# A change to a kernel

A Trainium2 kernel in Tile. Each change is traced through the code before it is run; then its result is given, and at the end why.

## The inputs

From the reference program:

~~~python
D_MODEL = 1024
BATCH = 1
SEQ = 512
DEPTH = 1
CTX_LEN = 256
GRID_W = 64
CHUNK = 128
RET_HEADS = 4
RET_DK = 256
RET_DV = 256
RET_W = RET_HEADS * RET_DK
ML_HEADS = 4
ML_DK = 256
ML_DV = 256
ML_W = ML_HEADS * ML_DK
CONV_W = 3
N_ML_GATES = 4 * ML_HEADS
N_GROUPS = 4
EXP_PER_GROUP = 8
N_EXPERTS = N_GROUPS * EXP_PER_GROUP
TOP_K = 2
D_EXPERT = 512
MOE_BLOCK = 128
DN_ALPHA = (2 * DEPTH) ** 0.25
DN_BETA = (8 * DEPTH) ** -0.25
ROPE_BASE = 10000.0
LN_EPS = 1e-5
NEG_INF = -1e30
IN_SIZES = [RET_W, RET_W, RET_W, RET_W, ML_W, ML_W, ML_W, ML_W, N_ML_GATES, D_MODEL, D_MODEL]
IN_COLS = int(sum(IN_SIZES))
IN_SPLITS = np.cumsum(IN_SIZES)[:-1].tolist()
kernel_name = "hybrid_retention_mlstm_hmoe_dit"
F32 = jnp.float32
_first_inputs = setup_inputs
_narrow_inputs = setup_inputs
~~~

The reference program's inputs, by name, type and shape:

~~~text
x: float32 [1, 512, 1024]
c: float32 [1, 1024]
ctx: float32 [1, 256, 1024]
c_ctx: float32 [1024]
w_ada: float32 [1, 1024, 6144]
b_ada: float32 [1, 6144]
w_in: float32 [1, 1024, 10256]
b_mgate: float32 [1, 16]
ml_conv_w: float32 [1, 3, 2048]
ml_conv_b: float32 [1, 2048]
ret_decay_logit: float32 [1, 2, 4]
w_ret_branch: float32 [1, 1024, 1024]
w_ml_branch: float32 [1, 1024, 1024]
w_out: float32 [1, 1024, 1024]
ln1_g: float32 [1, 1024]
ln1_b: float32 [1, 1024]
w_rg: float32 [1, 1024, 4]
b_rg: float32 [1, 4]
w_re: float32 [1, 1024, 32]
b_re: float32 [1, 32]
w_e1: float32 [1, 32, 1024, 512]
w_e3: float32 [1, 32, 1024, 512]
w_e2: float32 [1, 32, 512, 1024]
ln2_g: float32 [1, 1024]
ln2_b: float32 [1, 1024]
~~~

## The kernel

This version passes the check below. Parts that the changes do not touch are left out, as marked.

~~~python
from contextlib import ExitStack
import numpy as np
import concourse.bass as bass
import concourse.tile as tile
from concourse import mybir
F32 = mybir.dt.float32
F32R = mybir.dt.float32r
BF = mybir.dt.bfloat16
I32 = mybir.dt.int32
AF = mybir.ActivationFunctionType
OP = mybir.AluOpType
AX = mybir.AxisListType
PSUM = bass.MemoryType.PSUM
DRAM = bass.MemoryType.DRAM
P = 128
D = 1024
T = 512
TC = 256
NK = 8
# ... lines 20 to 23 left out
YB = 3
# ... lines 25 to 45 left out
        np.eye(P, dtype=f),
# ... lines 47 to 54 left out
def build(tc, I, out, dbg=None):
    nc = tc.nc
    V, S, G, PE, SP = nc.vector, nc.scalar, nc.gpsimd, nc.tensor, nc.sync
# ... lines 58 to 61 left out
    def f32(t):
        return t.bitcast(F32) if t.dtype == F32R else t
# ... lines 64 to 72 left out
    SP.dma_start(small, I["small"][:, 0:192])
    ident = small[:, 0:128]
    iota = small[:, 128:192]
    w_in = I["w_in"][0]
# ... lines 77 to 81 left out
        V.tensor_scalar(b, v.bitcast(I32), 1, None, op0=OP.logical_shift_right)
# ... lines 83 to 103 left out
        V.tensor_scalar(z, e, 2.0, None, op0=OP.add)
# ... lines 105 to 111 left out
        V.scalar_tensor_tensor(w, w, 1.0, z, op0=OP.add, op1=OP.mult)
        V.tensor_scalar(z, x, 0.0, None, op0=OP.min)
# ... lines 114 to 134 left out
    pj = stg.enter_context(tc.tile_pool(name="pj", bufs=2, space=PSUM))
    pq = ES()
    pac = pq.enter_context(tc.tile_pool(name="pac", bufs=4, space=PSUM))
# ... lines 138 to 167 left out
    ahead = ready.append
# ... lines 169 to 186 left out
    sp0 = st.enter_context(tc.tile_pool(name="s0", bufs=1))
    sw = st.enter_context(tc.tile_pool(name="sw", bufs=2))
    sps = st.enter_context(tc.tile_pool(name="sps", bufs=1, space=PSUM))
    def columns(name, h):
        c = COL[name] + 256 * h
        return w_in[:, c:c + 256]
    crow = sp0.tile([16, P], F32, name="crow")
    SP.dma_start(crow[0:8, :], I["c"][0].rearrange("(j p) -> j p", p=P))
    SP.dma_start(crow[8:16, :], I["c_ctx"].rearrange("(j p) -> j p", p=P))
    xt = {}
    def row_load(i, src):
        t = sw.tile([P, 2, D], F32, tag="xt", name="xt")
        SP.dma_start(t, src.rearrange("(i p) d -> p i d", p=P))
        xt[i], xt[i + 1] = t[:, 0, :], t[:, 1, :]
    row_load(2, I["x"][0, 0:256])
    row_load(4, I["x"][0, 256:512])
    wada, brow, raws = {}, {}, []
# ... lines 204 to 214 stand in the diff
    V.memset(ones32, 1.0)
    cst = sp0.tile([P, NK, 32], F32, name="cst")
    csg = sp0.tile([P, 16], F32, name="csg")
    xs = sp0.tile([P, 6, 2], F32, name="xs")
    rstd = sp0.tile([P, 6], F32, name="rstd")
    xn = sp0.tile([P, NK, 6 * P], F32, name="xn")
    mod = sp0.tile([P, 16, 2], F32, name="mod")
    scp = sp0.tile([P, NK, 2], F32, name="scp")
    def row_norm(tiles):
        for i in tiles:
            bn = sw.tile([P, 2, 6], F32, tag="bn", name="bn")
            for k in range(2):
                V.bn_stats(bn[:, k, :], xt[i][:, k * 512:(k + 1) * 512])
            V.bn_aggr(xs[:, i, :], bn.rearrange("p a b -> p (a b)"))
        a, b = tiles[0], tiles[-1] + 1
        V.tensor_copy(rstd[:, a:b], rsqrt(sw, xs[:, a:b, 1], [P, b - a], EPS, tag=f"rs{b - a}"))
        for i in tiles:
            V.tensor_scalar(xt[i], xt[i], xs[:, i, 0:1], rstd[:, i:i + 1], op0=OP.subtract, op1=OP.mult)
    def row_turn(tiles):
        a, b = tiles[0], tiles[1] + 1
        for j in range(0, NK, 2):
            px = pj.tile([P, 2, 2, P], F32, tag="pj", name="px")
            for jj in range(2):
                for i in range(2):
                    PE.transpose(px[:, jj, i, :], xt[tiles[i]][:, (j + jj) * P:(j + jj + 1) * P], ident)
            S.activation(xn[:, j:j + 2, a * P:b * P], px.rearrange("p j i t -> p j (i t)"), AF.Copy)
    def modulation(n):
        w = wada[n]
        pm = sps.tile([P, 512], F32, tag="pm", name="pm")
        for j in range(NK):
# ... lines 245 to 251 stand in the diff
            PE.transpose(pt[:, k * P:(k + 1) * P], part[:, k * P:(k + 1) * P], ident)
        V.tensor_reduce(mod[:, 4 * n:4 * n + 4, :], pt.rearrange("p (t g r) -> p t r g", t=4, g=4)[:, :, 0:2, :],
                        axis=AX.X, op=OP.add)
        if n >= 2:
            V.tensor_scalar(scp[:, 4 * n - 8:4 * n - 4, :], mod[:, 4 * n:4 * n + 4, :], 1.0, None, op0=OP.add)
    def modulated(v, js):
        dst, lo, hi = ((u_lat, 256, 768), (u_ctx, 0, 256))[v]
        rest = []
        for j in js:
# ... lines 261 to 267 stand in the diff
    first = [[pac.tile([P, T], F32, tag="acc", name="ps_q") for b in range(2)] for a in range(2)]
    EN = mybir.EngineType
    with tc.manual_schedule(engines={EN.PE, EN.DVE, EN.Activation}):
        pc = sps.tile([P, 512], F32, tag="pt", name="pc")[:, 0:16]
        PE.transpose(pc, crow, ident[0:16, 0:16])
        S.activation(csg, pc, AF.Tanh, scale=0.5)
        V.scalar_tensor_tensor(csg, csg, 1.0, pc, op0=OP.add, op1=OP.mult)
        V.tensor_scalar(cs, csg, 0.5, None, op0=OP.mult)
# ... lines 276 to 284 stand in the diff
        modulated(0, range(4))
        ws.append(piece_parts(raws[1], True))
        row_norm((0, 1))
        for a in range(2):
# ... lines 289 to 303 stand in the diff
        with ES() as es:
            gp = es.enter_context(tc.tile_pool(name="gp", bufs=1, side="right"))
            cum = gp.tile([P, 256], F32, name="cum")
            SP.dma_start(cum, I["small"][:, 384:640])
            graw = gp.tile([P, NK, 16], F32, name="graw")
            SP.dma_start(graw, w_in[:, COL["mg"]:COL["mg"] + 16].rearrange("(j p) f -> p j f", p=P))
            gw = [gp.tile([P, NK, 16], F32R, name=f"gw{s}") for s in range(2)]
            split(gw, graw, lambda a: a)
            bg = gp.tile([16, 1], F32, name="bg")
            SP.dma_start(bg, I["b_mgate"][0].rearrange("(p o) -> p o", o=1))
            rows16 = gp.tile([16, 768], F32, name="rows16")
            ps = pj.tile([16, T], F32, tag="pj", name="ps_gl")
            feat(ps, gw, lambda a: a, u_lat)
            S.activation(rows16[:, 256:768], ps, AF.Identity, bias=bg)
            ps = pj.tile([16, TC], F32, tag="pj", name="ps_gc")
            feat(ps, gw, lambda a: a, u_ctx)
            S.activation(rows16[:, 0:256], ps, AF.Identity, bias=bg)
            yield
            ps = pj.tile([P, 6, 16], F32, tag="pj", name="ps_gt")
# ... lines 323 to 337 left out
            for d in range(2):
                c = slice(4 * d, 4 * d + 4)
                ps = pj.tile([P, 6, 4], F32, tag="pj", name="ps_b")
# ... lines 341 to 346 left out
            for lo, n in ((0, 2), (2, 4)):
                ps = pj.tile([8, n, P], F32, tag="pj", name="ps_a")
# ... lines 349 to 355 left out
            scan = V.tensor_tensor_scan
            scan(MF, A8, zero, 0.0, op0=OP.max, op1=OP.max)
            scan(MB[:, 255::-1], A8[:, 255::-1], zero[:, 0:256], 0.0, op0=OP.max, op1=OP.max)
            V.tensor_copy(MB[:, 768:769], MB[:, 0:1])
            scan(MB[:, 767:255:-1], A8[:, 767:255:-1], zero[:, 0:512], MB[:, 768:769], op0=OP.max, op1=OP.max)
            V.tensor_scalar(neg[0], MF[:, 256:768], -1.0, None, op0=OP.mult)
            V.tensor_scalar(neg[1], MB[:, 257:769], -1.0, None, op0=OP.mult)
            yield
            ps = pj.tile([P, 4, 2, 8], F32, tag="pj", name="ps_m")
            for i in range(4):
                for d in range(2):
                    PE.transpose(ps[:, i, d, :], neg[d][:, i * P:(i + 1) * P], ident[0:8, 0:8])
            for d in range(2):
                c = slice(4 * d, 4 * d + 4)
                V.tensor_sub(emT[:, :, c], ps[:, :, d, c], B[:, 2:6, c])
            S.activation(emT, emT, AF.Exp)
    st.close()
# ... lines 373 to 380 stand in the diff
    v = [qkv.tile([P, 6, 258], F32R, name=f"v{s}") for s in range(2)]
    G.memset(f32(v[0][:, :, 256:257]), 1.0)
    G.memset(f32(v[0][:, :, 257:258]), 0.0)
    G.memset(f32(v[1][:, :, 256:258]), 0.0)
    def split(dst, src, sl):
        S.activation(sl(dst[0]), src, AF.Copy)
        V.tensor_sub(sl(dst[1]), src, f32(sl(dst[0])))
    def values(name, h):
        w = wcol(name, h)
        for pair in range(3):
            yield
            ps = pj.tile([P, 2, 256], F32, tag="pj", name="ps_v")
            for s in range(2):
                if pair == 0:
                    tok(ps[:, s, :], w, u_ctx, s)
                else:
                    tok(ps[:, s, :], w, u_lat, 2 * pair - 2 + s)
            split(v, ps, lambda a: a[:, 2 * pair:2 * pair + 2, 0:256])
    def gate_tok(name, h, dst, silu):
        w = wcol(name, h)
        for pair in range(2):
            yield
            ps = pj.tile([P, 2, 256], F32, tag="pj", name="ps_g")
            for s in range(2):
                yield
                tok(ps[:, s, :], w, u_lat, 2 * pair + s)
            d = dst[:, 2 * pair:2 * pair + 2, :]
            S.activation(d, ps, AF.Tanh, scale=0.5)
            if silu:
                V.scalar_tensor_tensor(d, d, 1.0, ps, op0=OP.add, op1=OP.mult)
            else:
                V.tensor_scalar(d, d, 1.0, None, op0=OP.add)
    def gate_feat(g, n):
        w = wcol("gr" if g == 0 else "gm", n)
        for c in range(2):
            yield
            ps = pj.tile([P, T], F32, tag="pj", name="ps_t")
            feat(ps, w, lambda a: a[:, c * P:(c + 1) * P], u_lat)
            tg = att.tile([P, T], F32, tag="tg", name="tg")
# ... lines 420 to 429 stand in the diff
            if alive:
                alive = next(b, 0) is None
        drain(b)
    def finish(branch, h, qh, hs, gate, eps, silu):
        st_ = att.tile([P, 2, 2], F32, tag="st", name="st")
        for s in range(2):
            bn = att.tile([P, 6], F32, tag="bn", name="bn")
            V.bn_stats(bn, hs[s])
            V.bn_aggr(st_[:, s, :], bn)
        rs = rsqrt(att, st_[:, :, 1], [P, 2], eps, scale=0.5, tag="rs")
        hn = finp.tile([P, 2, 256], F32, tag="hn", name="hn")
# ... lines 441 to 453 stand in the diff
        rt = finp.tile([P, 2, 256], F32, tag="rt", name="rt")
        S.activation(rt, pt, AF.Copy)
        SP.dma_start(br_d[branch][256 * h:256 * h + 256, 256 * qh:256 * qh + 256].rearrange("(c p) t -> p c t", p=P), rt)
    def scores(kt, qh):
        ps = pst.tile([P, 256], F32, tag="ps_s", name="ps_s")
        for c in range(2):
            mm3(ps, [x[:, c, kt * P:(kt + 1) * P] for x in k], [x[:, c, qh * 256:(qh + 1) * 256] for x in q], c == 0, c == 1)
        return ps
    mrs = ES()
    def mod_rows():
        mw = mrs.enter_context(tc.tile_pool(name="mw", bufs=2, side="right"))
        for n in range(4):
            acc = mw.tile([P, D], F32, tag="macc", name="macc", bufs=1)
            G.memset(acc, 0.0)
            SP.dma_start(acc[0:1, :], I["b_ada"][0:1, (n + 2) * D:(n + 3) * D])
            for j in range(NK):
                w = mw.tile([P, D], F32, tag="mw", name="mw")
                SP.dma_start(w, I["w_ada"][0, j * P:(j + 1) * P, (n + 2) * D:(n + 3) * D])
                S.activation(w, w, AF.Copy, scale=cs[:, j:j + 1])
                G.tensor_add(acc, acc, w)
                yield
            row = mw.tile([1, D], F32, tag="mrow", name="mrow_", bufs=1)
            for c in range(2):
                ps = pj.tile([P, 512], F32, tag="pj", name="ps_m")
                PE.matmul(ps, onesf, acc[:, c * 512:(c + 1) * 512], start=True, stop=True)
# ... lines 479 to 486 stand in the diff
    SP.dma_start(dpos, I["dist"][0])
    dneg = rp.tile([P, 1152], F32, name="dneg")
    SP.dma_start(dneg, I["dist"][1])
    def decay(h):
        e = rp.tile([P, 896 + 640], F32, tag="dec", name="dec")
        t = rp.tile([P, 896], F32, tag="dect", name="dect")
        f, b = lg[:, h:h + 1], lgn[:, h:h + 1]
        S.activation(e[:, 0:896], dpos[:, 0:896], AF.Exp, scale=f)
        S.activation(t, dneg[:, 256:1152], AF.Exp, scale=b)
        G.tensor_mul(e[:, 0:896], e[:, 0:896], t)
        S.activation(e[:, 896:], dpos[:, 512:1152], AF.Exp, scale=f)
        S.activation(t[:, 0:640], dneg[:, 0:640], AF.Exp, scale=b)
        G.tensor_add(e[:, 896:], e[:, 896:], t[:, 0:640])
        return e
    def rotate(dst, off, w, pss=()):
        pss = list(pss)
        for b in range(len(pss), 2):
            yield
            ps = pac.tile([P, T], F32, tag="acc", name="ps_q")
            feat(ps, w, rot_cols(b), u_lat)
            pss.append(ps)
        t1 = r2.tile([P, 2, T], F32, tag="rt1", name="rt1", bufs=1)
        t2 = r2.tile([P, 2, T], F32, tag="rt2", name="rt2", bufs=1)
# ... lines 510 to 515 left out
        split(dst, t1, lambda a: a[:, :, off:off + T])
    def ret_qkv(h, w, dec):
        yield from rotate(q, 0, w, () if h else first[0])
        w = wcol("rk", h, True) if h else ws[1]
        dec.append(decay(h))
        yield from rotate(k, TC, w, () if h else first[1])
        yield
        ps = pj.tile([P, 2, TC], F32, tag="pj", name="ps_k")
# ... lines 524 to 527 left out
    def ret_att(h, dec, gate):
        units = [(qh, kt) for qh in range(2) for kt in range(6)]
        pend = {}
        acc = None
        def front(n):
            qh, kt = units[n]
            ps = scores(kt, qh)
            if kt < 2:
                o = 896 + qh * 256 - kt * P + P
            else:
                o = qh * 256 - (kt - 2) * P + 384
            a = r2.tile([P, 256], F32, tag="a", name="a")
            V.tensor_mul(a, ps, dec[:, o:o + 256])
            hl = [r2.tile([P, 256], F32R, tag=f"a{s}", name=f"a{s}", bufs=3) for s in range(2)]
# ... lines 542 to 546 left out
        for n, (qh, kt) in enumerate(units):
# ... lines 548 to 550 left out
            if n == 8:
                flush()
            if kt == 0:
                acc = pac.tile([P, 2, 256], F32, tag="acc", name="acc")
            hl = pend.pop(n)
            for s in range(2):
                sl = slice(s * P, (s + 1) * P)
                PE.matmul(acc[:, s, :], hl[0][:, sl], v[0][:, kt, 0:256], start=(kt == 0 and s == 0), stop=False)
                PE.matmul(acc[:, s, :], hl[0][:, sl], v[1][:, kt, 0:256], start=False, stop=False)
                PE.matmul(acc[:, s, :], hl[1][:, sl], v[0][:, kt, 0:256], start=False, stop=(kt == 5 and s == 1))
            if kt == 5:
                finish(0, h, qh, [acc[:, 0, :], acc[:, 1, :]], gate, 256.0 * EPS, True)
    nxt = ws[0]
    for h in range(H):
        dec = []
        drain(ret_qkv(h, nxt, dec))
        gate = att.tile([P, 4, 256], F32, tag="gate", name="gate", bufs=1)
# ... lines 568 to 574 left out
        nxt = ready.pop()
        if h == 0:
            mod_step, fill_step = mod_rows(), y_fill()
    drain(mod_step)
    drain(fill_step)
    mrs.close()
    rt_s.close()
    ml_s = ES()
    mp = ml_s.enter_context(tc.tile_pool(name="mp", bufs=1))
    m2 = ml_s.enter_context(tc.tile_pool(name="m2", bufs=2))
    pen = mp.tile([P, 512], F32, name="pen")
    SP.dma_start(pen, I["pen"])
    cw = mp.tile([P, 16, 4], F32, name="cw")
    for j in range(3):
        SP.dma_start(cw[:, :, j:j + 1], I["ml_conv_w"][0, j].rearrange("(f p o) -> p f o", p=P, o=1))
    SP.dma_start(cw[:, :, 3:4], I["ml_conv_b"][0].rearrange("(f p o) -> p f o", p=P, o=1))
    V.tensor_scalar(cw[:, 0:8, :], cw[:, 0:8, :], 0.5, None, op0=OP.mult)
    V.tensor_scalar(cw[:, 8:16, :], cw[:, 8:16, :], 0.5 / 16, None, op0=OP.mult)
    def conv_silu(ps, n, f, dst, c, off):
# ... lines 594 to 599 left out
        V.scalar_tensor_tensor(y, t, 1.0, y, op0=OP.add, op1=OP.mult)
        split(dst, y, lambda a: a[:, c, off:off + n])
    def ml_qkv(h, w):
        for c in range(2):
            yield
            ps = pj.tile([P, T], F32, tag="pj", name="ps_q")
            feat(ps, w, lambda a: a[:, c * P:(c + 1) * P], u_lat)
            conv_silu(ps, T, 2 * h + c, q, c, 0)
        w = wcol("mk", h)
        for c in range(2):
            yield
            ps = pj.tile([P, T], F32, tag="pj", name="ps_k")
            feat(ps, w, lambda a: a[:, c * P:(c + 1) * P], u_lat)
            conv_silu(ps, T, 8 + 2 * h + c, k, c, TC)
        for c in range(2):
            yield
            ps = pj.tile([P, TC], F32, tag="pj", name="ps_k")
            feat(ps, w, lambda a: a[:, c * P:(c + 1) * P], u_ctx)
            conv_silu(ps, TC, 8 + 2 * h + c, k, c, 0)
        yield from values("mv", h)
    def neg_rows(h):
        nm = m2.tile([P, 2, T], F32, tag="nm", name="nm", bufs=1)
        for d in range(2):
            r = 4 * d + h
            ps = pj.tile([P, T], F32, tag="pj", name="ps_n")
# ... lines 625 to 627 left out
    def ml_att(h, nm, gate):
        units = [(qh, kt) for qh in range(2) for kt in range(6)]
        pend = {}
        def span(d, qh, kt):
            if kt < 2:
                return 0, 256, None
            r = kt - 2 - 2 * qh
# ... lines 635 to 641 left out
        def front(n):
            qh, kt = units[n]
            ps = scores(kt, qh)
            res = []
            for d in range(2):
                sp_ = span(d, qh, kt)
                if sp_ is None:
                    res.append(None)
# ... lines 650 to 652 left out
                nmv = nm[:, d, qh * 256 + lo:qh * 256 + hi]
# ... lines 654 to 664 left out
                res.append((hl, lo, hi))
# ... lines 666 to 669 left out
        acc = None
        for n, (qh, kt) in enumerate(units):
# ... lines 672 to 674 left out
            if n == 8:
                flush()
            if kt == 0:
                acc = [[pac.tile([P, 258], F32, tag="acc", name="acc") for s in range(2)] for d in range(2)]
            res = pend.pop(n)
            for d in range(2):
# ... lines 681 to 683 left out
                for s in range(2):
# ... lines 685 to 687 left out
                    last = kt == 2 + 2 * qh + s if d == 0 else kt == 5
                    PE.matmul(acc[d][s], hl[0][:, sl], v[0][:, kt, :], start=(kt == 0), stop=False)
                    PE.matmul(acc[d][s], hl[0][:, sl], v[1][:, kt, :], start=False, stop=False)
                    PE.matmul(acc[d][s], hl[1][:, sl], v[0][:, kt, :], start=False, stop=last)
            if kt == 5:
                hs = []
                for s in range(2):
                    qt = 2 * qh + s
                    rd = m2.tile([P, 2], F32, tag="rd", name="rd")
                    for d in range(2):
                        den = acc[d][s][:, 256:257]
                        V.tensor_scalar(rd[:, d:d + 1], den, -1.0, emT[:, qt, 4 * d + h:4 * d + h + 1],
                                        op0=OP.mult, op1=OP.max)
                        V.tensor_max(rd[:, d:d + 1], den, rd[:, d:d + 1])
                    V.reciprocal(rd, rd)
                    hh = m2.tile([P, 256], F32, tag="hh", name="hh")
                    S.activation(hh, acc[0][s][:, 0:256], AF.Copy, scale=rd[:, 0:1])
                    V.scalar_tensor_tensor(hh, acc[1][s][:, 0:256], rd[:, 1:2], hh, op0=OP.mult, op1=OP.add)
                    hs.append(hh)
                finish(1, h, qh, hs, gate, EPS, False)
    b2 = ES()
    def branch_in(pool, brw, b):
        raw = brw.tile([P, NK, T], F32, tag="brw", name="brw")
        for j in range(0, NK, 2):
            SP.dma_start(raw[:, j:j + 2, :], br_d[b][j * P:(j + 2) * P, :].rearrange("(j p) t -> p j t", p=P))
        hl = [pool.tile([P, NK, T], F32R, name=f"b{b}{s}") for s in range(2)]
        for j in range(NK):
            split(hl, raw[:, j, :], lambda a: a[:, j, :])
# ... lines 716 to 722 stand in the diff
            yield from gate_feat(1, h)
            if h + 1 < H:
                ahead(wcol("mq", h + 1))
                return
            w = piece(I["w_ret_branch"][0, :, 0:256])
            us.close()
            rpool = b2.enter_context(tc.tile_pool(name="rpool", bufs=1, side="right", reuse_waits="tile"))
            brw = b2.enter_context(tc.tile_pool(name="brw", bufs=1, side="right", reuse_waits="tile"))
            ahead((w, branch_in(rpool, brw, 0), brw))
        weave(ml_att(h, nm, gate), fill())
        nxt = ready.pop()
    ml_s.close()
    hd.close()
    pq.close()
    if dbg is not None and "br0" in dbg:
        for g in range(2):
            SP.dma_start(dbg[f"tanh{g}"], tanh_d[g])
# ... lines 740 to 745 left out
    def branch(b, hl, wname, w=None):
        for n in range(4):
            w = w if w and n == 0 else piece(I[wname][0, :, 256 * n:256 * n + 256])
            if b == 1:
                w_out(n)
            for c in range(2):
# ... lines 752 to 754 left out
                ps = pj.tile([P, T], F32, tag="pj", name="ps_b")
                feat(ps, w, lambda a: a[:, c * P:(c + 1) * P], hl)
                if b == 0:
                    V.scalar_tensor_tensor(y1[:, f, :], tg, 1.0, ps, op0=OP.add, op1=OP.mult)
                    if f == 1:
                        flush()
# ... lines 761 to 764 left out
    w, rhl, brw = nxt
    branch(0, rhl, "w_ret_branch", w)
# ... lines 767 to 774 left out
    def w_out(n):
        c = slice(256 * n, 256 * n + 256)
        raw = rawp.tile([P, NK, 256], F32, tag="raw", name="raw")
        SP.dma_start(raw, I["w_out"][0, :, c].rearrange("(j p) f -> p j f", p=P))
# ... lines 779 to 781 left out
        G.tensor_mul(raw, raw, g1.rearrange("p (o f) -> p o f", o=1).to_broadcast([P, NK, 256]))
        for k_ in range(0, NK, 2):
            split(wo, raw[:, k_:k_ + 2, :], lambda a: a[:, k_:k_ + 2, c])
    branch(1, mhl, "w_ml_branch")
# ... lines 786 to 793 left out
    def ring_slots(n, side, stack):
        pool = stack.enter_context(tc.tile_pool(name=f"ring{len(slots)}", bufs=1, side=side, reuse_waits="tile"))
# ... lines 796 to 798 left out
    def load(n):
# ... lines 800 to 803 left out
        if m < 2:
            t = pool.tile([P, NK, FE], F32, tag=tag, name=f"w{m}")
            SP.dma_start(t, I[("w_e1", "w_e3")[m]][0, e].rearrange("(p j) f -> p j f", j=NK))
        else:
            t = pool.tile([P, 4, D], F32, tag=tag, name="w2")
            SP.dma_start(t, I["w_e2"][0, e].rearrange("(j p) f -> p j f", p=P))
        W.setdefault(e, []).append(t)
# ... lines 811 to 820 left out
    l1g = rows(bc, "l1g", I["ln1_g"][0])
    l1b = rows(bc, "l1b", I["ln1_b"][0])
    wr = bc.tile([P, NK, 36], F32, name="wr")
    SP.dma_start(wr[:, :, 0:4], I["w_rg"][0].rearrange("(p j) e -> p j e", j=NK))
    SP.dma_start(wr[:, :, 4:36], I["w_re"][0].rearrange("(p j) e -> p j e", j=NK))
    rb = bc.tile([P, 36], F32, name="rb")
    SP.dma_start(rb[:, 0:4], I["b_rg"][0:1, :].to_broadcast([P, 4]))
    SP.dma_start(rb[:, 4:36], I["b_re"][0:1, :].to_broadcast([P, 32]))
    rc = bc.tile([P, 192], F32, name="rc")
    SP.dma_start(rc, I["small"][:, 192:384])
# ... lines 831 to 846 left out
    SP.dma_start(eoff, I["small"][:, 320:352])
# ... lines 848 to 855 left out
    V.tensor_scalar(sc2, sc2, 1.0, None, op0=OP.add)
    def rsqrt1(var, eps):
        v = p2.tile([P, 1], F32, tag="rnv", name="rs_v")
        V.tensor_scalar(v, var, eps, None, op0=OP.add)
# ... lines 860 to 897 left out
    for a, src in enumerate((I["ln1_g"][0], I["ln1_b"][0], mod_d[1], mod_d[2])):
# ... lines 899 to 903 left out
    for hf in range(2):
        js = slice(4 * hf, 4 * hf + 4)
        R = p2.tile([P, D], F32, tag="up", name="R")[:, 0:576].rearrange("p (j a e) -> p j a e", j=4, a=4)
        G.tensor_mul(R[:, :, 3, :], wr[:, js, :], each(2, js))
        G.tensor_mul(R[:, :, 2, :], wr[:, js, :], each(3, js))
        G.tensor_mul(R[:, :, 0, :], R[:, :, 2, :], each(1, js))
        G.tensor_mul(wr[:, js, :], R[:, :, 2, :], each(0, js))
# ... lines 911 to 921 left out
        V.reduce_max(m, src, axis=AX.X)
# ... lines 923 to 928 left out
        V.reduce_max(mx, c, axis=AX.X)
# ... lines 930 to 987 left out
    for i in range(4):
        SP.dma_start(xrs[i], I["x"][0, i * P:(i + 1) * P, :])
    for n in range(RING[0]):
        load(n)
    def affine(z, st, dst, gain, bias, by=lambda a: a):
        mv, rs = st
        V.scalar_tensor_tensor(by(dst), z, mv[:, 0:1], by(gain), op0=OP.subtract, op1=OP.mult)
        V.scalar_tensor_tensor(dst, dst, rs, bias, op0=OP.mult, op1=OP.add)
    def affine_a(z, st, dst, gain, bias, by=lambda a: a, eng=G):
# ... lines 997 to 999 left out
        S.activation(by(dst), z, AF.Identity, bias=nb, scale=rs)
        G.tensor_mul(dst, dst, gain)
        eng.tensor_add(dst, dst, bias)
# ... lines 1003 to 1029 left out
    def turn(i):
        zj = xrs[i].rearrange("p (q j) -> p j q", j=NK)
        for b in range(2):
            ps = pr.tile([P, 512], F32, tag="ps_t", name="ps_t", bufs=2)
            for j in range(4):
                PE.transpose(ps[:, j * P:(j + 1) * P], zj[:, 4 * b + j, :], ident)
            ZT[i, b] = ps
# ... lines 1037 to 1054 left out
    def logits_b(i, dst):
        m2, r2 = TWO[i]
        V.scalar_tensor_tensor(LT[i], C[:, 2, :], m2[:, 0:1], LT[i], op0=OP.mult, op1=OP.add)
        yield
        V.scalar_tensor_tensor(dst, LT[i], r2, C[:, 3, :], op0=OP.mult, op1=OP.add)
# ... lines 1060 to 1077 left out
    with tc.manual_schedule(engines={EN.PE, EN.DVE, EN.Activation, EN.Pool}):
# ... lines 1079 to 1083 left out
        def weave(i):
            product(i, 0, range(3))
            turn(i - 1)
# ... lines 1087 to 1106 left out
        part_1(0, G)
# ... lines 1108 to 1112 left out
        part_2(0, G)
# ... lines 1114 to 1124 left out
        part_1(1, G)
# ... lines 1126 to 1131 left out
        part_2(1, G)
# ... lines 1133 to 1137 left out
        part_1(2, G)
# ... lines 1139 to 1143 left out
        turn(3)
# ... lines 1145 to 1149 left out
        part_2(2, G)
# ... lines 1151 to 1162 left out
        part_1(3, G, hi)
        part_2(3, G, hi)
# ... lines 1165 to 1175 left out
    V.tensor_scalar(nblk, cnt, 31, None, op0=OP.add)
    V.tensor_scalar(nblk, nblk, 5, None, op0=OP.logical_shift_right)
    ov = p2.tile([P, NE], F32, tag="ov", name="ov", bufs=1)
    V.tensor_scalar(ov, nblk, -2.0, 0.0, op0=OP.add, op1=OP.max)
    V.scalar_tensor_tensor(ov, ov, 0.5, ov, op0=OP.is_gt, op1=OP.add)
    nil = p2.tile([P, NE], F32, tag="nil", name="nil", bufs=1)
    V.memset(nil, 0.0)
    V.tensor_tensor_scan(obase, ov, nil, 0.0, op0=OP.add, op1=OP.add)
# ... lines 1184 to 1191 left out
    mr = mo.enter_context(tc.tile_pool(name="mr", bufs=2, side="right", reuse_waits="tile"))
    mb = mo.enter_context(tc.tile_pool(name="mb", bufs=2, reuse_waits="tile"))
    m1p = mo.enter_context(tc.tile_pool(name="m1p", bufs=1, reuse_waits="tile"))
    ring_slots(RING[2], "left", mo)
    hps = mo.enter_context(tc.tile_pool(name="hps", bufs=2, space=PSUM))
    tps = mo.enter_context(tc.tile_pool(name="tps", bufs=1, space=PSUM))
    yps = mo.enter_context(tc.tile_pool(name="yps", bufs=1, space=PSUM))
# ... lines 1199 to 1214 left out
    def slots_in(xg, n, GN):
        xT = mb.tile([P, NK, 64], F32, tag="xT", name="xT")
        step = 4 if GN == 2 else 2
        for j in range(0, NK, step):
            V.tensor_copy(xT[:, j:j + step, :], xg[j // step][:, :, n, :])
        return xT
    def stored(o):
        for q_ in scat:
            tc.declare_no_dep(o.ins, q_.ins, reason="each slot has its own rows")
        scat.append(o)
# ... lines 1225 to 1230 left out
    def turned(h):
        pt = tps.tile([P, 512], F32, tag="tp", name="ps_ht")[:, 0:P].rearrange("p (c s) -> p c s", c=2)
        for c in range(2):
            PE.transpose(pt[:, c, :], h[:, c * P:(c + 1) * P], ident[0:64, 0:64])
        hT = mb.tile([P, 2, 64], F32, tag="hT", name="hT")
        S.activation(hT, pt, AF.Copy)
        return hT
    def hidden(xT, w):
        hs = []
        for b in range(2):
            c = slice(256 * b, 256 * b + 256)
            ps = hps.tile([P, 512], F32, tag="ph", name="ps_h")
            for kt in range(NK):
                if b == 1 and kt == 4:
                    hs[0] = turned(hs[0])
                PE.matmul(ps[0:64, 0:256], xT[:, kt, :], w[0][:, kt, c], start=(kt == 0), stop=(kt == NK - 1))
                PE.matmul(ps[64:128, 0:256], xT[:, kt, :], w[1][:, kt, c], start=(kt == 0), stop=(kt == NK - 1))
            hs.append(swiglu(ps))
        return hs
    def output(hs, w2, yt):
        py = yps.tile([P, 512], F32, tag="py", name="ps_y")
        for b in range(2):
            hT = turned(hs[b]) if b else hs[0]
            for kt in range(2 * b, 2 * b + 2):
                for a in range(2):
                    PE.matmul(py[64 * a:64 * a + 64, :], hT[:, kt - 2 * b, :], w2[:, kt, 512 * a:512 * a + 512],
                              start=(kt == 0), stop=(kt == 3))
        V.tensor_mul(yt, py, g2)
    def hidden_q(xo, b, w):
        ps = hps.tile([P, 512], F32, tag="ph", name="ps_h")
        for kt in range(NK):
            o = P * (kt % 4) + 32 * b
            x = xo[kt // 4][:, o:o + 32]
# ... lines 1264 to 1267 left out
    def output_q(h, w2, yq, row):
        hT = turned(h)
        py = yps.tile([P, 512], F32, tag="py", name="ps_y")
        for kt in range(4):
            for a in range(4):
                PE.matmul(py[32 * a:32 * a + 32, 0:256], hT[:, kt % 2, 32 * (kt // 2):32 * (kt // 2) + 32],
                          w2[:, kt, 256 * a:256 * a + 256], start=(kt == 0), stop=(kt == 3))
        V.tensor_mul(yq, py[:, 0:256], g2q)
        for a in range(4):
            stored(G.dma_start(y_d[row, 256 * a:256 * a + 256], yq[32 * a:32 * a + 32, :]))
    def more():
        sb = m1p.tile([P, 4, P], BF, tag="sb", name="osb")
        for b in range(2):
            V.tensor_tensor(sb[:, :, 64 * b:64 * b + 64], iota.rearrange("p (o s) -> p o s", o=1).to_broadcast([P, 4, 64]),
                            rme[:, :, b:b + 1].to_broadcast([P, 4, 64]), op=OP.is_equal)
        oxs = []
        for c in range(2):
            ps = hps.tile([P, 512], F32, tag="ph", name="ps_or")
            for i in range(4):
                for s_ in range(3):
                    PE.matmul(ps, sb[:, i, :], u2[s_][:, i, 512 * c:512 * c + 512],
                              start=(i == 0 and s_ == 0), stop=(i == 3 and s_ == 2))
            ox = mr.tile([P, 512], F32, tag="ox", name="ox")
            S.activation(ox, ps, AF.Copy)
            oxs.append(ox)
        return oxs
# ... lines 1294 to 1300 stand in the diff
            (V.tensor_copy if c else S.copy)(xo[c], px)
        return xo
    def part(w, xo, b, yq, row):
        h = hidden_q(xo, b, w)
        return lambda: output_q(h, w[2], yq[:, b, :], row)
    def several(e, w, n, xT, yt, yq):
        for b in range(2):
            V.tensor_scalar(rme[:, :, b:b + 1], rm[:, :, e:e + 1], -64.0 * (b + 1), None, op0=OP.add)
# ... lines 1309 to 1320 stand in the diff
            q1()
            q2()
        with tc.If(n > 5):
            part(w, xo, 3, yq, row(3))()
        with tc.If(n > 6):
            V.tensor_scalar(rme, rme, -64.0, None, op0=OP.add)
            with tc.For_i(6, n, 2) as i:
                V.tensor_scalar(rme, rme, -64.0, None, op0=OP.add)
                xo = more_in(more())
                for b in range(2):
                    part(w, xo, b, yq, bass.ds(base + i * 32 + (32 * b - 64), 32))()
    early = sum(RING) - 3
    for n in range(RING[0], early):
        load(n)
    for b in range(2):
        SP.dma_start(g2[64 * b:64 * b + 64, :], mod_d[3, 512 * b:512 * b + 512].rearrange("(o d) -> o d", o=1).to_broadcast([64, 512]))
    for b in range(4):
# ... lines 1338 to 1356 left out
    with tc.manual_schedule(engines={EN.PE}):
        for e in range(NE):
            w = W.pop(e)
# ... lines 1360 to 1362 left out
            yt = mr.tile([P, 512], F32, tag="yt", name="yt", bufs=YB)
            yq = mr.tile([P, 4, 256], F32, tag="yq", name="yq")
            xT = xnext
# ... lines 1366 to 1371 left out
            with tc.If(n < 3) as one:
                output(hidden(xT, w), w[2], yt)
            with one.Else():
                several(e, w, n, xT, yt, yq)
            for m in range(3):
                load(3 * e + m + sum(RING))
            for a in range(2):
                stored(SP.dma_start(y_d[e * 64:e * 64 + 64, 512 * a:512 * a + 512], yt[64 * a:64 * a + 64, :]))
# ... lines 1380 to 1385 left out
    for a, name in enumerate(("ln2_g", "ln2_b")):
        SP.dma_start(l2[:, a, :], I[name][0:1, :].to_broadcast([P, D]))
# ... lines 1388 to 1393 left out
    for i in range(4):
        for k in range(2):
            G.indirect_dma_start(out=ys[k][:, i, :], out_offset=None, in_=y_d,
# ... lines 1397 to 1399 left out
    for i in range(4):
        banks = ((gps, "g0"), (gps, "g1")), ((gps, "g2"), (gps, "g3")), ((hps, "ph"), (hps, "ph")), ((yps, "py"), (tps, "tp"))
        zs.append([pool.tile([P, 512], F32, tag=tag, name="ps_z") for pool, tag in banks[i]])
# ... lines 1403 to 1431 left out
    def finish_row(i):
        for c in range(2):
# ... lines 1434 to 1437 left out
            G.tensor_add(z, z, l2[:, 1, h])
            SP.dma_start(out[i * P:(i + 1) * P, h], z)
    for i in range(4):
        run(total(i))
        if i in (1, 2):
            run(finish_row(i - 1))
    run(finish_row(2))
    mo.close()
    root.close()
_INS = ["x", "c", "ctx", "c_ctx", "w_ada", "b_ada", "w_in", "b_mgate", "ml_conv_w", "ml_conv_b", "ret_decay_logit",
        "w_ret_branch", "w_ml_branch", "w_out", "ln1_g", "ln1_b", "w_rg", "b_rg", "w_re", "b_re",
        "w_e1", "w_e3", "w_e2", "ln2_g", "ln2_b"]
def kernel(**inputs):
    import concourse.bacc as bacc
    from concourse.bass_utils import run_bass_kernel_spmd
    nc = bacc.Bacc("TRN2", target_bir_lowering=False, num_devices=1)
    arrays, aps = {}, {}
    for name, a in [(n, inputs[n]) for n in _INS] + list(constants().items()):
        a = np.ascontiguousarray(a)
# ... lines 1457 to 1463 stand in the diff
~~~

## The check

Each version is built for the chip and then run in the instruction-level simulator with its race detector on. The run must end, and the outputs must be finite and agree with the reference within bounds. A version can fail by a data race, a semaphore race, a deadlock, NaN or inf, wrong values, a read of memory that it has not written, or a refusal by the build. The simulator fills memory that was never written with NaN and refuses most reads of bytes that still belong to an earlier tile. Tile gives a tile its slot at its first write; tiles of one tag take their slots in the order in which the code first writes them, while other ready work may be reordered; a deadlock over slots is found when the kernel is built. The race detector takes semaphore waits and drains, with what follows from them, as order. Queue order serves between TensorE's matmuls and transposes, except in the row-tile case below; on another engine it does not order a compute instruction's write after an earlier compute instruction's read, whatever the distance. It also counts as data races, when nothing orders them, two engines on one PSUM bank and 32-partition quadrant, reads included; two matmuls from different row tiles of one tiling mode into one bank and quadrant; and two Pool instructions in which different Q7 cores both read or both write the same 16 partitions, the cores being counted from each operand's start partition. A wait on an engine's compute instruction covers its earlier compute instructions. Most reads of SBUF or PSUM bytes last written under another tensor's name are refused, padding included.

## Change 1, to the kernel above

~~~diff
--- before.py
+++ after.py
@@ -204,11 +204,11 @@
     for n in (0, 2, 1, 3):
         wada[n] = sw.tile([P, NK, 512], F32, tag="wada", name="wada", bufs=3)
         SP.dma_start(wada[n], I["w_ada"][0, :, n * 512:(n + 1) * 512].rearrange("(j p) f -> p j f", p=P))
-        brow[n] = sw.tile([1, 512], F32, tag="brow", name="brow")
+        brow[n] = sw.tile([1, 512], F32, tag="brow", name="brow", bufs=3)
         SP.dma_start(brow[n], I["b_ada"][0:1, n * 512:(n + 1) * 512])
         if n == 2:
             raws = [piece_raw(columns(a, 0)) for a in ("rq", "rk")]
-            row_load(0, I["ctx"][0])
+    row_load(0, I["ctx"][0])
     lg0 = modp.tile([P, 8], F32, name="lg0")
     SP.dma_start(lg0, I["ret_decay_logit"][0].rearrange("(o a) b -> o (a b)", o=1).to_broadcast([P, 8]))
     ones32 = sp0.tile([1, 32], F32, name="ones32")
@@ -245,7 +245,7 @@
             g = j % 4
             PE.matmul(pm[32 * g:32 * g + 32, :], cst[:, j, :], w[:, j, :], start=(j < 4), stop=(j >= 4 and g > 0))
         PE.matmul(pm[0:32, :], ones32, brow[n], start=False, stop=True)
-        part = sw.tile([P, 512], F32, tag="part", name="part")
+        part = sw.tile([P, 512], F32, tag="part", name="part", bufs=1)
         S.activation(part, pm, AF.Copy)
         pt = sps.tile([P, 512], F32, tag="pt", name="pt")
         for k in range(4):
@@ -261,7 +261,7 @@
             uu = sw.tile([P, hi - lo], F32, tag=f"uu{v}", name="uu")
             V.tensor_scalar(uu, xn[:, j, lo:hi], scp[:, j, v:v + 1], mod[:, j, v:v + 1], op0=OP.mult, op1=OP.add)
             S.activation(dst[0][:, j, :], uu, AF.Copy)
-            rest.append(lambda j=j, uu=uu: (G if v else V).tensor_sub(dst[1][:, j, :], uu, f32(dst[0][:, j, :])))
+            rest.append(lambda j=j, uu=uu: V.tensor_sub(dst[1][:, j, :], uu, f32(dst[0][:, j, :])))
             if len(rest) > 1:
                 rest.pop(0)()
         rest.pop()()
@@ -276,9 +276,10 @@
         for v in range(2):
             V.tensor_copy(cst.rearrange("p j (r v) -> p v j r", v=2)[:, v],
                           cs[:, 8 * v:8 * v + 8].rearrange("p (j o) -> p j o", o=1).to_broadcast([P, NK, 16]))
-        row_norm((2, 3, 4, 5))
+        row_norm((2, 3))
+        row_norm((4, 5))
+        row_turn((2, 3))
         modulation(0)
-        row_turn((2, 3))
         row_turn((4, 5))
         ws = [piece_parts(raws[0], True)]
         modulation(2)
@@ -289,15 +290,19 @@
             for j in range(4):
                 for b in range(2):
                     feat(first[a][b], ws[a], rot_cols(b), u_lat, [j])
-                if (a, j) in ((0, 3), (1, 3)):
-                    modulation(1 + 2 * a)
-        row_turn((0, 1))
-        modulated(0, range(4, 8))
+                if (a, j) == (0, 3):
+                    modulation(1)
+                if (a, j) == (1, 1):
+                    row_turn((0, 1))
+                    modulation(3)
+                    modulated(0, (4, 5))
+                    modulated(1, range(4))
+                    modulated(0, (6, 7))
+        modulated(1, range(4, 8))
         for j in range(4, 8):
             for a in range(2):
                 for b in range(2):
                     feat(first[a][b], ws[a], rot_cols(b), u_lat, [j])
-        modulated(1, range(NK))
     V.tensor_copy(lg, log_sigmoid(sp0, lg0, [P, 8], tag="lgs"))
     V.tensor_scalar(lgn, lg[:, 4:8], -1.0, None, op0=OP.mult)
     def ml_gates():
@@ -373,8 +378,8 @@
     fp = ES()
     finp = fp.enter_context(tc.tile_pool(name="finp", bufs=1))
     hd = ES()
-    qkv = hd.enter_context(tc.tile_pool(name="qkv", bufs=1))
-    att = hd.enter_context(tc.tile_pool(name="att", bufs=2))
+    qkv = hd.enter_context(tc.tile_pool(name="qkv", bufs=1, reuse_waits="tile"))
+    att = hd.enter_context(tc.tile_pool(name="att", bufs=2, reuse_waits="tile"))
     pst = hd.enter_context(tc.tile_pool(name="pst", bufs=2, space=PSUM))
     q = [qkv.tile([P, 2, T], F32R, name=f"q{s}") for s in range(2)]
     k = [qkv.tile([P, 2, 768], F32R, name=f"k{s}") for s in range(2)]
@@ -420,10 +425,10 @@
             S.activation(tg, ps, AF.Tanh, scale=0.5)
             r = 256 * n + c * P
             SP.dma_start(tanh_d[g][r:r + P, :], tg)
-    def drain(gen):
+    def drain(gen, pool=None):
         for n, _ in enumerate(gen):
             if n == 2:
-                flush()
+                flush(pool)
     def weave(a, b):
         alive = True
         for _ in a:
@@ -441,13 +446,13 @@
         for s in range(2):
             V.tensor_scalar(hn[:, s, :], hs[s], st_[:, s, 0:1], rs[:, s:s + 1], op0=OP.subtract, op1=OP.mult)
         V.tensor_mul(hn, hn, gate[:, 2 * qh:2 * qh + 2, :])
-        late.append(lambda: turn(branch, h, qh, hn))
+        late.append(lambda pool: turn(branch, h, qh, hn, pool))
     late = []
-    def flush():
+    def flush(pool=None):
         while late:
-            late.pop(0)()
-    def turn(branch, h, qh, hn):
-        pt = pj.tile([P, 2, 256], F32, tag="pj", name="ps_f")
+            late.pop(0)(pool)
+    def turn(branch, h, qh, hn, pool):
+        pt = (pool or pj).tile([P, 2, 256], F32, tag="acc" if pool else "pj", name="ps_f")
         for c in range(2):
             for s in range(2):
                 PE.transpose(pt[:, c, s * P:(s + 1) * P], hn[:, s, c * P:(c + 1) * P], ident)
@@ -479,8 +484,8 @@
                 S.activation(row[:, c * 512:(c + 1) * 512], ps[0:1, :], AF.Copy)
             SP.dma_start(mod_d[n:n + 1, :], row)
     rt_s = ES()
-    rp = rt_s.enter_context(tc.tile_pool(name="rp", bufs=1))
-    r2 = rt_s.enter_context(tc.tile_pool(name="r2", bufs=2))
+    rp = rt_s.enter_context(tc.tile_pool(name="rp", bufs=1, reuse_waits="tile"))
+    r2 = rt_s.enter_context(tc.tile_pool(name="r2", bufs=2, reuse_waits="tile"))
     trig = rp.tile([P, 2, T], F32, name="trig")
     SP.dma_start(trig, I["trig"].rearrange("p (a t) -> p a t", a=2))
     dpos = rp.tile([P, 1152], F32, name="dpos")
@@ -716,7 +721,7 @@
         return hl
     for h in range(H):
         nm = neg_rows(h)
-        drain(ml_qkv(h, nxt))
+        drain(ml_qkv(h, nxt), pac)
         gate = att.tile([P, 4, 256], F32, tag="gate", name="gate", bufs=1)
         def fill(h=h, gate=gate):
             yield from gate_tok("mo", h, gate, False)
@@ -1294,7 +1299,7 @@
     def more_in(oxs):
         xo = []
         for c in range(2):
-            px = yps.tile([P, 512], F32, tag="py", name="ps_ox")
+            px = (tps if c else yps).tile([P, 512], F32, tag="tp" if c else "py", name="ps_ox")
             for j in range(4):
                 PE.transpose(px[:, j * P:(j + 1) * P], oxs[c][:, j * P:(j + 1) * P], ident)
             xo.append(mr.tile([P, 512], F32, tag="xo", name="xo"))
@@ -1309,12 +1314,11 @@
         base = nc.values_load(orow[0:1, e:e + 1], min_val=64 * NE, max_val=64 * NE + 1024)
         def row(b):
             return bass.ds(base + 32 * b, 32)
+        hs = hidden(xT, w)
         oxs = more()
-        hs = hidden(xT, w)
+        output(hs, w[2], yt)
         xo = more_in(oxs)
-        q0 = part(w, xo, 0, yq, row(0))
-        output(hs, w[2], yt)
-        q0()
+        part(w, xo, 0, yq, row(0))()
         with tc.If(n > 3):
             q1 = part(w, xo, 1, yq, row(1))
             q2 = part(w, xo, 2, yq, row(2))
@@ -1457,7 +1461,7 @@
         arrays[f"in_{name}_dram"] = a
         aps[name] = nc.dram_tensor(f"in_{name}_dram", a.shape, mybir.dt.from_np(a.dtype), kind="ExternalInput").ap()
     out = nc.dram_tensor("out_0_dram", (T, D), F32, kind="ExternalOutput").ap()
-    with tile.TileContext(nc) as tc:
+    with tile.TileContext(nc, schedule_with_timeline_sim=True) as tc:
         build(tc, aps, out)
     r = run_bass_kernel_spmd(nc, [arrays], core_ids=[0])
     return np.asarray(r.results[0]["out_0_dram"]).reshape(1, T, D)
~~~

### Trace

1. The diff, hunk by hunk.
 - Loads: `brow` goes to `bufs=3`; `row_load(0, ...)` moves behind the `wada` loop (tags `brow`, `wada`, `xt`).
 - `modulation`: `part` goes to `bufs=1`.
 - `modulated`: the residual subtraction for v=1 goes from Pool to Vector.
 - Opening schedule: `row_norm((2, 3, 4, 5))` is split in two, and `row_turn((2, 3))` moves before `modulation(0)`.
 - Feat loop: `row_turn((0, 1))`, `modulation(3)` and pieces of `modulated` move to (a, j) == (1, 1).
 - `qkv`, `att`, `rp`, `r2` get `reuse_waits="tile"`.
 - `drain`, `flush`, `turn`, `late` carry a pool; the mLSTM head puts `ps_f` under tag `acc` of `pac`.
 - `more_in`: c=1 takes bank `tp` instead of `py`.
 - `several`: hidden, more, output, more_in, part 0.
 - `TileContext` gets `schedule_with_timeline_sim=True`.

2. Does the load order close a cycle over `xt` or `wada`? `xt` has 2 slots, first written for tiles (2,3), (4,5), (0,1). The third needs `row_turn((2, 3))` finished. `wada` has 3 slots for n = 0, 2, 1, 3, so n=3 needs `modulation(0)`; `brow[3]` needs the same. If SP keeps code order, `row_load(0)` stands behind `wada[3]` and therefore behind `modulation(0)`. The first reader of `xt[0]` is `row_norm((0, 1))`, written after `modulation(0)`, `modulation(2)` and `modulated(0, range(4))`. None of those reads ctx rows. `modulation(0)` needs `wada[0]`, `brow[0]` and `cst`, all loaded or made earlier. No arrow points back.

3. Single-slot `part`: the next Activation write must wait for four `PE.transpose(pt[:, k * P...], part...)` of the previous modulation. Those precede the next modulation's matmuls in PE's order, and they wait only on the earlier `pt` being reduced by Vector. Trips 0, 2, 1, 3 run the same way. Space: `brow` gains 2048 bytes per partition, `part` loses 2048, and the four-wide rsqrt tag disappears, so the sum does not grow.

4. Split row_norm. `rs{b - a}` is `rs2` for (2,3), (4,5) and (0,1); shapes are all [P, 2]. `rstd[:, 2:4]`, `[:, 4:6]` and `[:, 0:2]` are each written before the `tensor_scalar` that reads them. The inside of `rsqrt` is partly left out; its result is copied into `rstd` at once, so nothing holds an older `rs2` tile through two later calls. `bn` alternates two slots with both uses on Vector, and Tile adds the waits.

5. Are modulated's inputs ready at the new places? `modulation(n)` fills `mod[:, 4n:4n+4]`; n=2 makes `scp[:, 0:4]`, n=3 makes `scp[:, 4:8]`. `modulated(0, (4, 5))` reads `mod` 4, 5 from n=1, run at (0, 3), and `scp` 4, 5 from n=3, run just before. `modulated(1, range(4))` reads `xn[:, j, 0:256]`, written by `row_turn((0, 1))` two lines earlier, with `scp` 0..3 from n=2. `(6, 7)` and `modulated(1, range(4,8))` follow n=3. The remaining feats at (1,2) and (1,3) use j = 2, 3, done before; the last loop uses u_lat 4..7, all written by then. Every read has an earlier writer.

6. Manual order and the `uu` ring. For js=(4,5): scale 4, copy 4, scale 5, copy 5, sub 4, then sub 5. For four values: scale 2 wants the slot of uu 0, whose `tensor_sub` was issued right after scale 1, on the same Vector order. The last pop empties the list. Vector may legally do the v=1 subtraction: `uu` and `dst[0]` are SBUF, both [P, 256], both starting at partition 0, and v=0 already uses the same form. The Trainium skill's Vector page warns that two SBUF inputs should start in one quadrant; these do.

7. PSUM in that phase: `pj` 2, `pac` 4, `sps` 2 (`pm`, `pt`) make 8 banks. The four `first` accumulators stay open while `px`, `pm`, `pt` are written. The Trainium skill's PSUM page says that `first_mm` clears bits of its own bank only, so transposes in other banks leave the open sums alone. `px` at (1, 1) turns over two slots, evacuated by Activation in code order: no cycle, since all three manual engines see dependency-consistent code order.

8. `reuse_waits="tile"` on four pools over the space of `st`. Question: could a new tile overwrite bytes still read by `xn` or `uu`? The name and its use on `mr`, `mb`, `rpool` indicate waits on the tiles under the new bytes; the builder's implementation is not visible. `q`, `k` and `v` are completely written: `k` at 0:256 and 256:768, `v` at 0:256 plus memsets on 256:258, so no stale padding is read. Nothing printed shows a missing wait, and the question stays as residual risk.

9. `ps_f` in `pac`. At n==2 of `drain(ml_qkv(h, nxt), pac)` the previous four `acc` tiles are taken. `turn` needs `hn`, made by `finish`, which contains the last reads of those accs, so a slot comes free before `pt` is written. `ml_att(h)` then first-writes four new accs, the fourth waiting at most for `S.activation(rt, pt, ...)`, which needs no acc. For h=0 the earlier accs are those of `ret_att`, same argument. [P, 2, 256] fp32 is 2048 bytes, one bank, and four transposes fill it before the read.

10. Arity of the closures: `late.append(lambda pool: ...)` is popped by `late.pop(0)(pool)`. `flush()` at n == 8 and at `f == 1` passes None, giving `pj`. `drain(mod_step)`, `drain(b)` and `drain(ret_qkv(...))` default to None. The later `def turn(i)` rebinds the name only after the `f == 1` flush, so no closure meets it. `hn` has one slot: the qh=0 turn runs at n == 8, before the n=11 finish, and the qh=1 turn at the next head's drain, or for the last mLSTM head at the `f == 1` flush. No deadlock.

11. `several`. `hidden` writes two `ph` tiles consumed by `swiglu`, with `hs[0]` turned through `tp`; `more` then takes two `ph`, emptied into two `ox`. `output` turns `hs[1]` through `tp`, accumulates `py` and empties it with `V.tensor_mul(yt, py, g2)`. `more_in` c=0 takes `py` after that multiply, c=1 takes `tp` after the `hT` copy. Neither earlier step waits on `more_in`. `rme` is set at the top, before `more`. `hs[1]` now lives across `more` only, which allocates no `h`.

12. Row-tile conflict in `tp`? `turned` transposes from 64 partitions, `px` from 128, into one bank. Between them stands Activation's read of `pt`, and after `px` Vector's copy to `xo[1]`; the slot release makes PE wait for both, so semaphores order the pairs. `px` writes all 512 columns that the copy reads. In `For_i`, `more_in` precedes both parts on each trip and `tp` is emptied by each. This closes.

13. `schedule_with_timeline_sim=True` alters the scheduler's timing model for engines outside manual order. The dependencies still generate the waits; whether the builder accepts the keyword cannot be read from the code.

14. Weighing: no step ended in a fault. The riskiest new access is `px` c=1 in the `tp` bank, closed by `S.activation(hT, pt, AF.Copy)` before it and the copy into `xo[1]` after it; the moved ctx load is closed by `row_turn((2, 3))` and `modulation(0)` preceding every reader. Residual risk lies in the tile-level reuse waits and the scheduler keyword. The forecast is that the version passes.

Verdict before the run: it passes the check (chance of passing: 83 in 100).

### Result

The version passed the check.

## Why change 1 passed

A near version read memory that it had not written, or went out of bounds:

~~~text
RuntimeError: Attempt to read data for sbuf tensor xn_149 (id: 39) accessed memory that's partially uninitialized
~~~

From that version to this one (the hunks that bear on the fault; 12 others are left out):

~~~diff
--- before.py
+++ after.py
@@ -277,5 +277,7 @@
             V.tensor_copy(cst.rearrange("p j (r v) -> p v j r", v=2)[:, v],
                           cs[:, 8 * v:8 * v + 8].rearrange("p (j o) -> p j o", o=1).to_broadcast([P, NK, 16]))
-        row_norm((2, 3, 4, 5))
+        row_norm((2, 3))
+        row_norm((4, 5))
+        row_turn((2, 3))
         modulation(0)
         row_turn((4, 5))
~~~

The latent rows could most easily have broken: `modulated(0, …)` reads `xn[:, j, lo:hi]` with columns 256 to 768. `row_turn((2, 3))` has a = 2, b = 4 and writes columns 256:512 for all eight j; `row_turn((4, 5))` writes 512:768; `row_turn((0, 1))` writes only 0:256. Change 1 moves `row_turn((2, 3))` between `row_norm((4, 5))` and `modulation(0)`, so all 512 latent columns are written before `modulated(0, range(4))`.

The near version has `row_norm((2, 3, 4, 5))`, `modulation(0)` and `row_turn((4, 5))`, but no `row_turn((2, 3))`. Columns 256:512 then have no writer. The message names `xn_149` as "partially uninitialized", which fits half a read being filled. It does not name the instruction; likely it is the first `V.tensor_scalar(uu, xn[:, j, lo:hi], …)`.

The deciding rule comes from the check and the message: most reads of memory never written are refused, this one among them. The covering columns come from the code. On a chip such a read would take whatever bytes were there (not run).

The trace in hindsight. Step 5 decided it, by matching `modulated` with its writers, but for `xn` it counted only columns 0:256; 256:512 and 512:768 were closed by "Every read has an earlier writer" without being counted.

False in step 5: "two lines earlier"; `row_turn((0, 1))` stands three lines above `modulated(1, range(4))`.

False in step 9: "For h=0 the earlier accs are those of `ret_att`"; retention head 3's `ret_att` makes two, and the two before them are `rotate`'s `ps_q`. Also false in step 9: `finish` "contains the last reads of those accs"; that holds for `ret_att`, but `ml_att` reads its accs for the last time before it calls `finish`, into `hh`. `hn` still depends on those reads, so the release argument survives.

False in step 3: the transposes "wait only on the earlier `pt` being reduced by Vector"; they also wait for `S.activation(part, pm, AF.Copy)` of their own modulation, which closes no cycle.

Steps 8 and 13 rested on unseen builder behaviour; step 8's `k` at 0:256 for the retention heads rests on left-out lines. The pass settles in the simulator that the keyword is accepted and that the reuse waits raised no fault.

To carry over. When a change moves or splits calls that each fill a slice of one tile, list the column range each call writes and check that together they cover the first read, not only that some writer comes earlier.
